# A change to a kernel

A Trainium2 kernel in raw Bass. Each change is traced through the code before it is run; then its result is given, and at the end why.

## The inputs

From the reference program:

~~~python
D_MODEL = 1024
BATCH = 1
SEQ = 256
DEPTH = 1
NORM_EPS = 1e-5
ATT_HEAD_DIM = 128
ATT_HEADS_PER_GROUP = 4
DILATED_GROUPS = ((128, 1), (512, 4), (2048, 16))
N_ATT_GROUPS = len(DILATED_GROUPS)
N_ATT_HEADS = N_ATT_GROUPS * ATT_HEADS_PER_GROUP
ATT_OUT_WIDTH = ATT_HEADS_PER_GROUP * ATT_HEAD_DIM
REL_BUCKETS = 32
REL_MAX_DIST = 2048
RET_HEADS = 4
RET_DK = 128
RET_DV = 256
RET_CHUNK = 128
ROPE_BASE = 10000.0
PROJ_SPLITS = (
    N_ATT_HEADS * ATT_HEAD_DIM, N_ATT_HEADS * ATT_HEAD_DIM, N_ATT_HEADS * ATT_HEAD_DIM,
    RET_HEADS * RET_DK, RET_HEADS * RET_DK,
    RET_HEADS * RET_DV, RET_HEADS * RET_DV,
    D_MODEL, D_MODEL,
)
PROJ_WIDTH = sum(PROJ_SPLITS)
PROJ_OFFSETS = tuple(int(v) for v in np.cumsum(PROJ_SPLITS)[:-1])
N_EXPERTS = 32
TOP_K = 4
D_EXPERT = 1024
SWIGLU_LIMIT = 7.0
SWIGLU_ALPHA = 1.702
MOE_BLOCK = 256
kernel_name = "hybrid_dilated_retention_moe_block"
_drawn_inputs = setup_inputs
def setup_inputs(seed: int = 0) -> dict:
    key = jax.random.key(seed)
    ks = jax.random.split(key, 16)
    D = D_MODEL
    nrm = jax.random.normal
    ret_w = RET_HEADS * RET_DV
    return {
        "x": nrm(ks[0], (BATCH, SEQ, D), jnp.float32),
        "norm_mix_g": 1.0 + 0.02 * nrm(ks[1], (DEPTH, D), jnp.float32),
        "w_in": nrm(ks[2], (DEPTH, D, PROJ_WIDTH), jnp.float32) * D ** -0.5,
        "rel_bias": 0.5 * nrm(ks[3], (REL_BUCKETS, N_ATT_HEADS), jnp.float32),
        "w_att_branch": nrm(ks[4], (DEPTH, ATT_OUT_WIDTH, D), jnp.float32) * ATT_OUT_WIDTH ** -0.5,
        "w_ret_branch": nrm(ks[5], (DEPTH, ret_w, D), jnp.float32) * ret_w ** -0.5,
        "w_out": nrm(ks[6], (DEPTH, D, D), jnp.float32) * D ** -0.5,
        "norm_ffn_g": 1.0 + 0.02 * nrm(ks[7], (DEPTH, D), jnp.float32),
        "w_router": nrm(ks[8], (DEPTH, D, N_EXPERTS), jnp.float32) * D ** -0.5,
        "b_router": 0.01 * nrm(ks[9], (DEPTH, N_EXPERTS), jnp.float32),
        "w1": nrm(ks[10], (DEPTH, N_EXPERTS, D, 2 * D_EXPERT), jnp.float32) * D ** -0.5,
        "b1": 0.01 * nrm(ks[11], (DEPTH, N_EXPERTS, 2 * D_EXPERT), jnp.float32),
        "w2": nrm(ks[12], (DEPTH, N_EXPERTS, D_EXPERT, D), jnp.float32) * D_EXPERT ** -0.5,
        "b2": 0.01 * nrm(ks[13], (DEPTH, N_EXPERTS, D), jnp.float32),
        "norm_final_g": 1.0 + 0.02 * nrm(ks[14], (D,), jnp.float32),
    }
def setup_inputs(seed=0):
    import zlib
    import numpy as np
    out = dict(_drawn_inputs(seed))
    spreads = {}
    factors = {'b1': 8.0, 'b2': 8.0, 'norm_final_g': 2.874}
    for name, (base, spread) in spreads.items():
        noise = np.random.default_rng([zlib.crc32(name.encode()), seed]).standard_normal(out[name].shape)
        drawn = base * np.exp(spread * noise) if base else spread * noise
        out[name] = jnp.asarray(drawn.astype(out[name].dtype))
    for name, factor in factors.items():
        out[name] = (out[name] * factor).astype(out[name].dtype)
    return out
~~~

## The kernel

This version passes the check below. Parts that the changes do not touch are left out, as marked.

~~~python
from contextlib import ExitStack
import numpy as np
import concourse.bass as bass
from concourse import mybir
ALU = mybir.AluOpType
ACT = mybir.ActivationFunctionType
AX = mybir.AxisListType
F32 = mybir.dt.float32
F32R = mybir.dt.float32r
BF16 = mybir.dt.bfloat16
I32 = mybir.dt.int32
U32 = mybir.dt.uint32
P = 128
D = 1024
T = 256
KC = D // P
TT = T // P
EPS = 1e-5
HALF = 512
SLOTS = 4
GROUPS = 3
N_ATT_HEADS = SLOTS * GROUPS
WINDOWS = ((128, 1), (512, 4), (2048, 16))
ATT_SCALE = 128.0 ** -0.5
REL_BUCKETS, REL_MAX_DIST = 32, 2048
MASKED = -1.0e30
RH = 4
DV = 256
N_EXP = 32
TOP_K = 4
F = 1024
CAP = 64
FQ = F // P
LIMIT = 7.0
ALPHA = 1.702
MAX_EXTRA = 16
W1_UNITS = 4
W1_ROWS = KC // W1_UNITS
W2_UNITS = 2
W2_ROWS = FQ // W2_UNITS
BIAS_ROWS = 3 * N_EXP
GROUP_COLS = [0, 512, 1024, 1536, 2048, 2560, 4608, 5120,
              3072, 3584, 4096, 5632, 6144, 6656, 7168,
              7680, 8192, 8704, 9216]
N_GROUPS = len(GROUP_COLS)
QK_GROUPS = 8
W_BUFS = 2
UNITS = 4
LAST_UNIT = N_GROUPS * UNITS
def host_constants():
# ... lines 51 to 65 left out
    before = (p[:, None] < p[None, :]).astype(f)
    ones = np.ones((P, P), f)
    slot = np.tile(np.arange(CAP, dtype=f), (P, 2))
# ... lines 69 to 81 left out
    item = np.tile((P - np.arange(P, dtype=f)), (1, 1))
    e_of = np.tile(np.arange(N_EXP, dtype=f), (P, 1))
    return {"c_early": early, "c_lasting": lasting, "c_decay": decay, "c_onehot": onehot,
            "c_mask": mask, "c_item": item, "c_expert": e_of}
def hybrid_block_kernel(nc, x_in, g_mix, w_in, rel_bias, w_att, w_ret, w_out, g_ffn, w_router, b_router,
                        w1, b1, w2, b2, g_final, c_early, c_lasting, c_decay, c_onehot, c_mask, c_item,
                        c_expert, out):
    with ExitStack() as ctx:
        def sb(name, shape, dt=F32):
            return ctx.enter_context(nc.sbuf_tensor(name, shape, dt))
        def sem(name):
            return ctx.enter_context(nc.semaphore(name))
        ps = ctx.enter_context(nc.psum_tensor("ps", [P, 8, HALF], F32))
        psf = ps[:, :, :].rearrange("p b n -> p (b n)")
        def bank(b, n=1):
            return psf[:, b * HALF:(b + n) * HALF]
        w1_ring = sb("w1_ring", [P, KC, 2 * F])
# ... lines 99 to 103 left out
               for b in range(W_BUFS)]
        w_parts = nc.alloc_sbuf_tensor_at("w_parts", [P, UNITS, 2, 2, HALF], F32R, offset=w1_ring_end - 4 * UNITS * 4 * HALF)
        xb = sb("xb", [P, TT, D])
        hT_lo = nc.alloc_sbuf_tensor_at("hT_lo", [P, KC, T], F32R, offset=nc.sbuf_base - 4 * TT * D)
        A_QK = sb("A_QK", [P, 8192 + 2048])
        mergedT_lo = nc.alloc_sbuf_tensor_at("mergedT_lo", [P, KC, T], F32R, offset=nc.sbuf_base - 4 * 10240)
        A_W = sb("A_W", [P, 8192])
        hT_hi = nc.alloc_sbuf_tensor_at("hT_hi", [P, KC, T], F32R, offset=nc.sbuf_base - 4 * 8192 + 4 * 5120)
        A_PT = sb("A_PT", [P, 2304])
        mergedT_hi = nc.alloc_sbuf_tensor_at("mergedT_hi", [P, KC, T], F32R, offset=nc.sbuf_base - 4 * 2304)
        gr = sb("gr", [P, TT, D])
        attT = sb("attT", [P, SLOTS, T])
        gain = sb("gain", [P, D])
# ... lines 117 to 148 left out
        st = w2_flat[:, 6400:7936].rearrange("p (h i) -> p h i", h=RH)
        rtmp = w2_flat[:, 4096:5120]
        wret = w2_flat.rearrange("p (k n) -> p k n", k=KC)
        chosen = A_QK[:, 0:TT * TOP_K * N_EXP].rearrange("p (t j e) -> p t j e", t=TT, j=TOP_K)
        weighed = A_QK[:, 512:512 + TT * TOP_K * N_EXP].rearrange("p (t j e) -> p t j e", t=TT, j=TOP_K)
        mask_f = A_QK[:, 1024:1088].rearrange("p (t e) -> p t e", t=TT)
        xT = A_QK[:, 2048:4096].rearrange("p (t k q) -> p t k q", t=TT, k=KC)
        xs = A_QK[:, 4096:7168].bitcast(BF16).rearrange("p (s t d) -> p s t d", s=3, t=TT)
        junk = A_QK[:, 7168:8192]
        xg = A_W[:, 0:2048].rearrange("p (t d) -> p t d", t=TT)
        rest = A_W[:, 2048:4096].rearrange("p (t d) -> p t d", t=TT)
        x2 = A_W[:, 6144:8192].rearrange("p (t d) -> p t d", t=TT)
        posm = A_QK[:, 8192:8448].rearrange("p (t c) -> p t c", t=TT)
        gates = A_QK[:, 8448:8704].rearrange("p (t c) -> p t c", t=TT)
        top = A_QK[:, 8704:8960]
        ids = top[:, 16:32].rearrange("p (t j) -> p t j", t=TT)
        gexp = top[:, 96:104].rearrange("p (t j) -> p t j", t=TT)
        gden = top[:, 104:106]
        lowest = top[:, 106:108].rearrange("p (t j) -> p t j", t=TT)
        sel = A_W[:, 0:CAP // 2].bitcast(BF16)
        XT = A_W[:, 2048:2560].rearrange("p (k s) -> p k s", k=KC)
        gl = A_W[:, 2560:3072]
        ul = A_W[:, 3072:3584]
        sg = A_W[:, 3584:4096]
        act_sb = A_W[:, 4096:4608]
        actT = A_W[:, 4608:5120]
        y_sb = A_W[:, 5120:5632]
        sc_w = A_W[:, 5632:5632 + T]
        s_w = A_QK[:, 9216:9472].rearrange("p (t s) -> p t s", t=TT)
        s_one = A_QK[:, 9472:9536].bitcast(BF16).rearrange("p (t s) -> p t s", t=TT)
        bias = bias_sb[0:BIAS_ROWS, :]
        bias_f = w2_flat[0:BIAS_ROWS, 4096:7168]
        lists = A_QK[0:1, 9600:9728]
        list_i = lists.bitcast(I32)
        mask_bf = sb("mask_bf", [P, TT, N_EXP], BF16)
        scratch = nc.dram_tensor("bias_scratch", (N_ATT_HEADS, 384), F32, kind="Internal").ap()
        ssq, rstd = small[:, 0:2], small[:, 2:4]
# ... lines 186 to 192 left out
        ssq2 = small[:, 112:116]
# ... lines 194 to 255 left out
        s_x2 = sem("residual_ready")
        s_x2sq = sem("residual_squares_summed")
        s_r2 = sem("residual_scales_ready")
        s_xg = sem("residual_gained")
        s_res = sem("residual_in_psum")
# ... lines 261 to 266 left out
        s_lg = sem("logits_done")
# ... lines 268 to 277 left out
        s_scattered = sem("scattered")
# ... lines 279 to 305 left out
                self.swe = sem(f"{name}_scatter_stored")
                self.chain = sem(f"{name}_vector_steps")
        main, extra = Steps("main"), Steps("extra")
        def load_w1(sp, s, e, u):
            rows = W1_ROWS * P
            src = w1[bass.ds(e, 1), u * rows:(u + 1) * rows, :].rearrange("e (p j) n -> p (e j) n", j=W1_ROWS)
            sp.dma_start(w1_ring[:, u * W1_ROWS:(u + 1) * W1_ROWS, :], src).then_inc(s.w1[u], 16)
        def load_w2(sp, s, e, u):
            rows = W2_ROWS * P
            src = w2[bass.ds(e, 1), u * rows:(u + 1) * rows, :].rearrange("e (p j) n -> p (e j) n", j=W2_ROWS)
            sp.dma_start(w2_ring[:, u * W2_ROWS:(u + 1) * W2_ROWS, :], src).then_inc(s.w2[u], 16)
        def rows_of(view):
            return view.rearrange("p (b q) -> p b q", q=P)
        def turned(view):
            return rows_of(view)[:, :, ::-1]
        def by_unit_row(view):
            return view.rearrange("q (u p j) -> q u j p", p=P, j=W1_ROWS)
        def in_unit_rows(view):
            return view.rearrange("q (u j p) -> q u j p", p=P, j=W1_ROWS)
        HALVES = [(t, h, slice(h * HALF, (h + 1) * HALF)) for t in range(TT) for h in range(2)]
        def unit_views(u):
            raw = win[u // UNITS % W_BUFS][:, 2 * (u % UNITS):2 * (u % UNITS) + 2, :]
            return raw, w_parts[:, u % UNITS, 0], w_parts[:, u % UNITS, 1]
        def wout_views(k):
            parts = w_parts[:, k % UNITS, :, :, :].rearrange("p m a n -> p m (a n)")
            return wout[:, k, :], parts[:, 0], parts[:, 1]
        block = ctx.enter_context(nc.Block())
        @block.sync
        def _(sp):
# ... lines 335 to 338 left out
            def load_win(g):
                if g >= W_BUFS:
                    sp.wait_ge(s_wl, UNITS * (g - W_BUFS + 1))
                for half in range(2):
                    src = w_in[half * HALF:(half + 1) * HALF, GROUP_COLS[g]:GROUP_COLS[g] + HALF]
                    sp.dma_start(win[g % W_BUFS][:, 4 * half:4 * half + 4, :],
                                 src.rearrange("(k p) n -> p k n", p=P)).then_inc(s_win[g % W_BUFS][half], 16)
            for g in range(17):
                load_win(g)
# ... lines 348 to 365 left out
            load_win(18)
            sp.dma_start(wout[:, 0:5, :], w_out[0:5 * P, :].rearrange("(k p) n -> p k n", p=P)).then_inc(s_wouta, 16)
            sp.wait_ge(s_wl, UNITS * 18)
            load_w1(sp, main, 0, 1)
            sp.wait_ge(s_wl, LAST_UNIT)
            load_w1(sp, main, 0, 0)
            sp.wait_ge(s_wu, LAST_UNIT)
            for t in range(TT):
                sp.dma_start(xb[:, t, :], x_in[t * P:(t + 1) * P, :]).then_inc(s_x[t], 16)
            sp.dma_start(wout[:, 5:8, :], w_out[5 * P:D, :].rearrange("(k p) n -> p k n", p=P)).then_inc(s_woutb, 16)
            sp.wait_ge(s_br, 4)
            for u in range(W2_UNITS):
                load_w2(sp, main, 0, u)
            sp.wait_ge(s_wo, TT)
            for u in range(2, W1_UNITS):
                load_w1(sp, main, 0, u)
            with sp.Fori(1, N_EXP) as e:
                for u in range(W1_UNITS):
                    sp.wait_ge(main.w1_used, e * W1_UNITS - (W1_UNITS - 1 - u))
                    load_w1(sp, main, e, u)
                for u in range(W2_UNITS):
                    sp.wait_ge(main.w2_used, e * W2_UNITS - (W2_UNITS - 1 - u))
                    load_w2(sp, main, e, u)
            sp.wait_ge(main.w1_used, N_EXP * W1_UNITS)
            sp.wait_ge(main.w2_used, N_EXP * W2_UNITS)
            sp.wait_ge(s_table, 1)
            n = sp.value_load(list_i[0:1, 0:1], min_val=0, max_val=MAX_EXTRA)
            with sp.If(n > 0):
                with sp.Fori(0, n) as i:
                    sp.wait_ge(s_scattered, i + N_EXP + 1)
                    e = sp.value_load(list_i[0:1, bass.ds(i + 32, 1)], min_val=0, max_val=N_EXP - 1)
                    for u in range(W1_UNITS):
                        load_w1(sp, extra, e, u)
                    for u in range(W2_UNITS):
                        load_w2(sp, extra, e, u)
            for t in range(TT):
# ... lines 402 to 407 left out
        def _(pool):
            pool.wait_ge(s_last, 16)
            pool.tensor_copy(before_bf[:, :], lasting[:, P:2 * P]).then_inc(s_bf, 1)
            pool.tensor_copy(ones_bf[:, :], lasting[:, 2 * P:3 * P]).then_inc(s_bf, 1)
            pool.memset(warm, 1.0).then_inc(s_bf, 1)
            pool.wait_ge(s_bload, 96)
            for c in range(3):
                cols = slice(c * D, (c + 1) * D)
                if c:
                    pool.wait_ge(s_bias, 4 * c)
                pool.tensor_copy(bias[:, cols], bias_f[:, cols]).then_inc(s_bias, 1)
                for part in (1, 2):
                    rows = slice(part * N_EXP, (part + 1) * N_EXP)
                    pool.wait_ge(s_bias, 4 * c + part)
                    pool.tensor_tensor(bias_f[rows, cols], bias_f[rows, cols], bias[rows, cols], ALU.subtract)\
                        .then_inc(s_rest_b, 1)
                    pool.wait_ge(s_rest_b, 3 * c + part)
                    pool.tensor_copy(bias[rows, cols], bias_f[rows, cols]).then_inc(s_bias, 1)
                rows = slice(2 * N_EXP, 3 * N_EXP)
                pool.wait_ge(s_bias, 4 * c + 3)
                pool.tensor_tensor(bias_f[rows, cols], bias_f[rows, cols], bias[rows, cols], ALU.subtract)\
                    .then_inc(s_rest_b, 1)
                pool.wait_ge(s_rest_b, 3 * c + 3)
                pool.tensor_copy(bias[rows, cols], bias_f[rows, cols]).then_inc(s_bias, 1)
            pool.wait_ge(s_bias, 12)
            pool.wait_ge(s_gain, 32)
            def gain_residual(t):
                for h in range(2):
                    pool.wait_ge(s_x2, 2 * t + h + 1)
                    cols = slice(h * HALF, (h + 1) * HALF)
                    pool.tensor_tensor(in_unit_rows(xg[:, t, cols]), in_unit_rows(x2[:, t, cols]),
                                       by_unit_row(gain[:, cols]), ALU.mult).then_inc(s_xg, 1)
            def second_rest(n, t, h):
                cols = slice(h * HALF, (h + 1) * HALF)
                pool.wait_ge(s_mid, n + 1)
                pool.tensor_tensor(rest[:, t, cols], rest[:, t, cols], xs[:, 1, t, cols], ALU.subtract)\
                    .then_inc(s_rest2, 1)
            gain_residual(0)
            gain_residual(1)
            second_rest(0, 0, 0)
            second_rest(1, 0, 1)
            second_rest(2, 1, 0)
            pool.memset(sc_w, 0.0).then_inc(main.swe, 1)
            pool.memset(y_sb, 0.0).then_inc(main.ye, 1)
            pool.wait_ge(s_gain, 48)
            pool.wait_ge(s_lhalf, 1)
            pool.tensor_tensor(xb[:, 1, HALF:D], junk[:, 0:HALF], gain[:, HALF:D], ALU.mult).then_inc(s_finp, 1)
        @block.scalar
        def _(act):
            def store_projection(g):
# ... lines 458 to 462 left out
                elif g < 8:
                    act.activation(A_QK[:, g * 1024:(g + 1) * 1024], bank(b, 2), ACT.Copy).then_inc(s_proje, 1)
                elif g < 11:
                    act.activation(vA[:, :, (g - 8) * HALF:(g - 7) * HALF], ps[:, b:b + 2, :], ACT.Copy).then_inc(s_proje, 1)
                elif g < 13:
                    act.activation(vR[:, :, (g - 11) * HALF:(g - 10) * HALF], ps[:, b:b + 2, :], ACT.Copy).then_inc(s_proje, 1)
                elif g < 15:
                    act.activation(gr[:, :, (g - 13) * HALF:(g - 12) * HALF], ps[:, b:b + 2, :], ACT.Silu).then_inc(s_proje, 1)
                else:
                    to = (gateA, gateR)[(g - 15) // 2][:, 4 * ((g - 15) % 2):4 * ((g - 15) % 2) + 4, :]
                    act.activation(to.rearrange("p c t -> p (c t)"), bank(b, 2), ACT.Sigmoid).then_inc(s_proje, 1)
            def high(u):
                raw, hi, _ = unit_views(u)
                act.wait_ge(s_win[u // UNITS % W_BUFS][u % UNITS // 2], 16 * (u // UNITS // W_BUFS + 1))
                if u >= UNITS:
                    act.wait_ge(s_wu, u - UNITS + 1)
                act.activation(hi, raw, ACT.Copy).then_inc(s_wh, 1)
            def store_and_split(g):
                for u in range(UNITS - 1):
                    high(UNITS * (g + 1) + u)
                store_projection(g)
                high(UNITS * (g + 1) + UNITS - 1)
# ... lines 485 to 515 left out
            def exps(s):
                act.wait_ge(s_max, s + 1)
                act.activation(probs[:, s % 2, :, 0:P], probs[:, s % 2, :, 0:P], ACT.Exp,
                               bias=negmax[:, 2 * s:2 * s + 1], accum_out=denom[:, 2 * s:2 * s + 1]).then_inc(s_exp, 1)
                act.activation(probs[:, s % 2, :, P:384], probs[:, s % 2, :, P:384], ACT.Exp,
                               bias=negmax[:, 2 * s + 1:2 * s + 2],
                               accum_out=denom[:, 2 * s + 1:2 * s + 2]).then_inc(s_exp, 1)
            def store_pt(s):
                for g in range(GROUPS):
                    act.wait_ge(s_pt, GROUPS * s + g + 1)
                    if s >= 2:
                        act.wait_ge(s_pv, s - 1)
                    act.activation(ptb[:, s % 2, g, :], ps[:, 4 + g, 0:384], ACT.Copy).then_inc(s_pte, 1)
# ... lines 529 to 550 left out
            def high_out(k):
                raw, hi, _ = wout_views(k)
                act.wait_ge(*((s_wouta, 16) if k < 5 else (s_woutb, 16)))
                act.wait_ge(s_wu, LAST_UNIT + k - UNITS + 1)
                act.activation(hi, raw, ACT.Copy).then_inc(s_wh, 1)
# ... lines 556 to 563 left out
            def square(n):
                t, h, cols = HALVES[n]
                act.wait_ge(s_x2, n + 1)
                if n:
                    act.wait_ge(s_x2sq, n)
                act.activation(junk[:, 0:HALF], x2[:, t, cols], ACT.Square, accum_out=ssq2[:, n:n + 1])\
                    .then_inc(s_x2sq, 1)
            def high_part(n):
                t, h, cols = HALVES[n]
                act.wait_ge(s_xg, n + 1)
                act.wait_ge(s_r2, t + 1)
                act.activation(xs[:, 0, t, cols], xg[:, t, cols], ACT.Copy, scale=rstd[:, t:t + 1]).then_inc(s_hi, 1)
            def middle_part(n):
                t, h, cols = HALVES[n]
                act.wait_ge(s_rest, n + 1)
                act.activation(xs[:, 1, t, cols], rest[:, t, cols], ACT.Copy).then_inc(s_mid, 1)
            def low_part(n):
                t, h, cols = HALVES[n]
                act.wait_ge(*((s_rest2, n + 1) if n < 3 else (s_rest2v, 1)))
                act.activation(xs[:, 2, t, cols], rest[:, t, cols], ACT.Copy).then_inc(s_lo, 1)
            def root(t):
                act.wait_ge(s_ms2, t + 1)
                act.activation(rstd[:, t:t + 1], rstd[:, t:t + 1], ACT.Sqrt, scale=1.0 / D).then_inc(s_root2, 1)
# ... lines 587 to 608 left out
            for t in range(TT):
                act.activation(by_unit_row(bank(4 + 2 * t, 2)), in_unit_rows(x2[:, t, :]), ACT.Copy).then_inc(s_res, 1)
            act.wait_ge(s_tk, 1)
            for t in range(TT):
                act.activation(gexp[:, t, :], top[:, 8 * t:8 * t + 4], ACT.Exp, bias=lowest[:, t, :],
                               accum_out=gden[:, t:t + 1]).then_inc(s_tke, 1)
            act.wait_ge(s_xg, 2 * TT)
            act.dma_start(gain[:, :], bass.AP(g_final.tensor, 0, [[0, P], [1, D]])).then_inc(s_gain, 16)
            def store_x(s, i):
                act.wait_ge(s.gathered, i + 1)
                act.activation(XT.rearrange("p k s -> p (k s)"), bank(2), ACT.Copy).then_inc(s.x, 1)
            def sigmoid(s, i):
                act.wait_ge(s.g, i + 1)
                act.activation(sg, gl, ACT.Sigmoid, scale=ALPHA).then_inc(s.sig, 1)
            def store_act_low(s, i):
                act.wait_ge(s.at, i * 2 + 1)
                act.activation(actT[:, 0:256], ps[:, 2, 0:256], ACT.Copy).then_inc(s.at_lo, 1)
            store_x(main, 0)
            with act.Fori(0, N_EXP - 1) as i:
# ... lines 628 to 637 left out
            with act.If(n > 0):
                with act.Fori(0, n) as i:
                    store_x(extra, i)
                    sigmoid(extra, i)
                    store_act_low(extra, i)
                act.wait_ge(s_scattered, n + N_EXP + 1)
                act.activation(warm, warm, ACT.Copy)
            act.wait_ge(s_scattered, N_EXP + 1)
            act.activation(junk, bank(4, 2), ACT.Square, accum_out=ssum[:, 0:1]).then_inc(s_lsq, 1)
            for n, t in enumerate((1, 0)):
                act.wait_ge(s_lms, n + 1)
                act.activation(ssum[:, t:t + 1], ssum[:, t:t + 1], ACT.Sqrt).then_inc(s_lroot, 1)
            act.wait_ge(s_lr, 1)
            act.wait_ge(s_lsq, 1)
            act.activation(junk[:, 0:HALF], bank(7), ACT.Copy, scale=ssum[:, 1:2]).then_inc(s_lhalf, 1)
        @block.tensor
        def _(pe):
            def transposes(src, first_bank, done):
                for c in range(KC):
                    for t in range(TT):
                        o = (c % 2) * T + t * P
                        mm = pe.transpose(ps[:, first_bank + c // 2, o:o + P], src[:, t, c * P:(c + 1) * P], ident)
                    if c % 2:
                        mm.then_inc(done, 1)
# ... lines 662 to 692 left out
            def rotate_pairs():
                pe.wait_ge(s_early, 16)
                pe.wait_ge(s_proje, 8)
                for i in range(2):
                    for h in range(RH):
                        mm = pe.matmul(psf[:, 4 * HALF + (4 * i + h) * T:4 * HALF + (4 * i + h + 1) * T], rot,
                                       qk[:, 6 + i, h, :], start=True, stop=True)
                    mm.then_inc(s_rotm, 1)
            def scores(s):
                if s == 0:
                    pe.wait_ge(s_rotd, 3)
                else:
                    pe.wait_ge(s_pte, GROUPS * s)
                for g in range(GROUPS):
                    pe.matmul(psf[:, 4 * HALF + g * T:4 * HALF + (g + 1) * T], qk[:, g, s, P:T], qk[:, 3 + g, s, :],
                              start=True, stop=True)
                for g in range(GROUPS):
                    mm = pe.matmul(ps[:, 6, g * P:(g + 1) * P], qk[:, g, s, 0:P], qk[:, 3 + g, s, 0:P],
                                   start=True, stop=True)
                mm.then_inc(s_sc, 1)
            def transpose_probs(s):
                pe.wait_ge(s_norm, TT * (s + 1))
                for g in range(GROUPS):
                    for n, (tile, k) in enumerate(((0, 0), (1, 0), (1, 1))):
                        mm = pe.transpose(ps[:, 4 + g, n * P:(n + 1) * P],
                                          probs[:, s % 2, g, (tile + k) * P:(tile + k + 1) * P], ident)
                    mm.then_inc(s_pt, 1)
# ... lines 720 to 733 left out
            def ret_scores():
                pe.wait_ge(s_rotd, 4)
                pe.wait_ge(s_pte, GROUPS * SLOTS)
                for h in range(RH):
                    if h == 3:
                        pe.wait_ge(s_pve, 3)
                    pe.matmul(ps[:, 4 + h, 0:T], qk[:, 7, h, 0:P], qk[:, 6, h, :], start=True, stop=True)
                    pe.matmul(ps[:, 4 + h, T:384], qk[:, 7, h, P:T], qk[:, 6, h, P:T], start=True, stop=True)\
                        .then_inc(s_rs, 1)
# ... lines 743 to 803 left out
            def add_out(k, t):
                mh, ml = mergedT_hi[:, k, t * P:(t + 1) * P], mergedT_lo[:, k, t * P:(t + 1) * P]
                for half in range(2):
                    o = bank(4 + 2 * t + half)
                    wh, wl = w_parts[:, k % UNITS, 0, half, :], w_parts[:, k % UNITS, 1, half, :]
                    pe.matmul(o, mh, wh, start=(k == 0), stop=False)
                    pe.matmul(o, mh, wl, start=False, stop=False)
                    mm = pe.matmul(o, ml, wh, start=False, stop=(k == KC - 1))
                return mm
            def transpose_x2(t):
                for h in range(2):
                    pe.wait_ge(s_x2, 2 * t + h + 1)
                    for c in range(4):
                        k = 4 * h + c
                        mm = pe.transpose(ps[:, 2 * t + h, c * P:(c + 1) * P], x2[:, t, k * P:(k + 1) * P], ident)
                    mm.then_inc(s_xt, 1)
            def logits(t):
                pe.wait_ge(s_xte, 2 * t + 2)
                for k in range(KC):
                    mm = pe.matmul(ps[:, t, 0:N_EXP], xT[:, t, k, :], wr_sb[:, k, :],
                                   start=(k == 0), stop=(k == KC - 1))
                mm.then_inc(s_lg, 1)
# ... lines 826 to 850 left out
            pe.matmul(ps[:, 3, 64:96], ones_bf[:, :], mask_bf[:, 1, :], start=False, stop=True).then_inc(s_pos, 1)
            def gather(s, i):
                pe.wait_ge(s.slots, i + 1)
                for k in range(KC):
                    for part in range(3):
                        for t in range(TT):
                            mm = pe.matmul(ps[:, 2, k * CAP:(k + 1) * CAP], xs[:, part, t, k * P:(k + 1) * P],
                                           s_one[:, t, :], start=(part == 0 and t == 0), stop=(part == 2 and t == 1))
                mm.then_inc(s.gathered, 1)
            def hidden(s, i):
                pe.wait_ge(s.x, i + 1)
                for k in range(KC):
                    if k % W1_ROWS == 0:
                        pe.wait_ge(s.w1[k // W1_ROWS], i * 16 + 16)
                    for c in range(4):
                        o = ps[CAP * (c % 2):CAP * (c % 2) + CAP, c // 2, :]
                        mm = pe.matmul(o, XT[:, k, :], w1_ring[:, k, c * HALF:(c + 1) * HALF],
                                       start=(k == 0), stop=(k == KC - 1))
                    if k % W1_ROWS == W1_ROWS - 1:
                        mm.then_inc(s.w1_used, 1)
                    if k == W1_ROWS - 1:
                        pe.wait_ge(s.sel, i + 1)
                        for c in range(4):
                            o = ps[CAP * (c % 2):CAP * (c % 2) + CAP, c // 2, :]
                            pe.matmul(o, sel[0:BIAS_ROWS, :], bias[:, c * HALF:(c + 1) * HALF], start=False, stop=False)
            def transpose_act(s, i):
                pe.wait_ge(s.act, i + 1)
                for j in range(4):
                    mm = pe.transpose(ps[:, 2 + j // 2, (j % 2) * P:(j % 2 + 1) * P], act_sb[:, j * P:(j + 1) * P], ident)
                    if j % 2:
                        mm.then_inc(s.at, 1)
            def transpose_slots(s, i):
                pe.wait_ge(s.wslots, i + 1)
                pe.wait_ge(s.at_lo, i + 1)
                for t in range(TT):
                    mm = pe.transpose(ps[:, 2, t * P:(t + 1) * P], s_w[:, t, :], ident)
                mm.then_inc(s.sw, 1)
            def project_down(s, i):
                pe.wait_ge(s.at_lo, i + 1)
                pe.wait_ge(s.at_hi, i + 1)
                for c in range(2):
                    pe.matmul(ps[CAP * c:CAP * c + CAP, 3, :], sel[0:BIAS_ROWS, :],
                              bias[:, 2 * F + c * HALF:2 * F + (c + 1) * HALF], start=True, stop=False)
                for q in range(FQ):
                    if q % W2_ROWS == 0:
                        pe.wait_ge(s.w2[q // W2_ROWS], i * 16 + 16)
                    for c in range(2):
                        lhs = actT[:, (q % 4) * P + (q // 4) * CAP:(q % 4) * P + (q // 4) * CAP + CAP]
                        mm = pe.matmul(ps[CAP * c:CAP * c + CAP, 3, :], lhs, w2_ring[:, q, c * HALF:(c + 1) * HALF],
                                       start=False, stop=(q == FQ - 1))
                    if q % W2_ROWS == W2_ROWS - 1:
                        mm.then_inc(s.w2_used, 1)
                    if q == W2_ROWS - 1:
                        transpose_slots(s, i)
            def scatter(s, i):
                pe.wait_ge(s.ye, i + 1)
                pe.wait_ge(s.swe, i + 1)
                for t in range(TT):
                    for c in range(2):
                        rows = slice(CAP * c, CAP * c + CAP)
                        mm = pe.matmul(bank(4 + 2 * t + c), sc_w[rows, t * P:(t + 1) * P], y_sb[rows, :], start=False,
                                       stop=True, skip_group_check=True)
                mm.then_inc(s_scattered, 1)
            pe.wait_ge(s_lo, 2 * TT)
            gather(main, 0)
            pe.wait_ge(s_bias, 12)
            with pe.Fori(0, N_EXP - 1) as i:
                hidden(main, i)
                pe.wait_ge(main.swe, i + 1)
                gather(main, i + 1)
                pe.wait_ge(s_res, TT)
                scatter(main, i)
                pe.wait_ge(main.x, i + 2)
                transpose_act(main, i)
                project_down(main, i)
            hidden(main, N_EXP - 1)
            scatter(main, N_EXP - 1)
            transpose_act(main, N_EXP - 1)
            project_down(main, N_EXP - 1)
            scatter(main, N_EXP)
            pe.wait_ge(s_table, 1)
            n = pe.value_load(list_i[0:1, 0:1], min_val=0, max_val=MAX_EXTRA)
            with pe.If(n > 0):
                with pe.Fori(0, n) as i:
                    gather(extra, i)
                    hidden(extra, i)
                    transpose_act(extra, i)
                    project_down(extra, i)
                    scatter(extra, i)
        @block.vector
        def _(dve):
            chain = [0]
            def link(ins):
                chain[0] += 1
                ins.then_inc(s_dve, 1)
                dve.wait_ge(s_dve, chain[0])
            def root_mean_square():
                dve.wait_ge(s_sq, TT)
                dve.tensor_scalar(rstd, ssq, 1.0 / D, EPS, ALU.mult, ALU.add).then_inc(s_ms, 1)
                dve.wait_ge(s_root, 1)
                link(dve.reciprocal(rstd, rstd))
            def low(u):
                raw, hi, lo = unit_views(u)
                dve.wait_ge(s_wh, u + 1)
                dve.tensor_tensor(lo, raw, hi.bitcast(F32), ALU.subtract).then_inc(s_wl, 1)
# ... lines 956 to 1007 left out
            def softmax_scales(s):
                dve.wait_ge(s_exp, 2 * s + 2)
                link(dve.reciprocal(rden[:, 2 * s:2 * s + 2], denom[:, 2 * s:2 * s + 2]))
                for t, keys in enumerate((slice(0, P), slice(P, 384))):
                    dve.tensor_scalar(probs[:, s % 2, :, keys], probs[:, s % 2, :, keys],
                                      rden[:, 2 * s + t:2 * s + t + 1], None, ALU.mult).then_inc(s_norm, 1)
            def store_att(s):
                dve.wait_ge(s_pv, s + 1)
                dve.tensor_copy(turned(attT[:, s, :]), rows_of(ps[:, 7, 0:T])).then_inc(s_pve, 1)
# ... lines 1017 to 1033 left out
            def ret_head(t, h):
                return psf[:, (4 + 2 * t) * HALF + h * DV:(4 + 2 * t) * HALF + (h + 1) * DV]
# ... lines 1036 to 1067 left out
            def low_out(k):
                raw, hi, lo = wout_views(k)
                dve.wait_ge(s_wh, LAST_UNIT + k + 1)
                dve.tensor_tensor(lo, raw, hi.bitcast(F32), ALU.subtract).then_inc(s_wl, 1)
# ... lines 1072 to 1088 left out
            def residual(t):
                dve.wait_ge(s_x[t], 32)
                dve.wait_ge(s_wo, t + 1)
                for h in range(2):
                    cols = slice(h * HALF, (h + 1) * HALF)
                    dve.tensor_tensor(in_unit_rows(x2[:, t, cols]), by_unit_row(xb[:, t, cols]),
                                      by_unit_row(bank(4 + 2 * t + h)), ALU.add).then_inc(s_x2, 1)
            def residual_scale(t):
                dve.wait_ge(s_x2sq, 2 * t + 2)
                dve.tensor_scalar(rstd[:, t:t + 1], ssq2[:, 2 * t:2 * t + 1], ssq2[:, 2 * t + 1:2 * t + 2], D * EPS, ALU.add,
                                  ALU.add).then_inc(s_ms2, 1)
                dve.wait_ge(s_root2, t + 1)
                dve.reciprocal(rstd[:, t:t + 1], rstd[:, t:t + 1]).then_inc(s_r2, 1)
                dve.wait_ge(s_r2, t + 1)
            def first_rest(n):
                t, h, cols = HALVES[n]
                dve.wait_ge(s_hi, n + 1)
                dve.scalar_tensor_tensor(rest[:, t, cols], xg[:, t, cols], rstd[:, t:t + 1], xs[:, 0, t, cols],
                                         ALU.mult, ALU.subtract).then_inc(s_rest, 1)
# ... lines 1108 to 1145 left out
            def slots(s, i, col):
                for t in range(TT):
                    last = dve.tensor_scalar(s_one[:, t, :], slot_ids[:, 0:CAP], posm[:, t, bass.ds(col, 1)], None,
                                             ALU.is_equal)
                last.then_inc(s.slots, 1)
# ... lines 1151 to 1188 left out
            def gated_slots(s, i, col):
                for t in range(TT):
                    last = dve.tensor_scalar(s_w[:, t, :], slot_ids, posm[:, t, bass.ds(col, 1)],
                                             gates[:, t, bass.ds(col, 1)], ALU.is_equal, ALU.mult)
                last.then_inc(s.wslots, 1)
            def choose_bias(s, col):
                dve.tensor_scalar(sel[0:BIAS_ROWS, :], lasting[0:BIAS_ROWS, 2 * P:2 * P + CAP],
                                  own[0:BIAS_ROWS, bass.ds(col, 1)], None, ALU.mult).then_inc(s.sel, 1)
            def activate(s, i):
                dve.wait_ge(s.w1_used, i * W1_UNITS + W1_UNITS)
                dve.tensor_scalar(gl, bank(0), LIMIT, None, ALU.min).then_inc(s.g, 1)
                dve.tensor_scalar(ul, bank(1), LIMIT, -LIMIT, ALU.min, ALU.max).then_inc(s.chain, 1)
                dve.wait_ge(s.chain, i * 2 + 1)
                dve.wait_ge(s.g, i + 1)
                dve.scalar_tensor_tensor(ul, ul, 1.0, gl, ALU.add, ALU.mult).then_inc(s.chain, 1)
                dve.wait_ge(s.chain, i * 2 + 2)
                dve.wait_ge(s.sig, i + 1)
                dve.tensor_tensor(act_sb.rearrange("s (j p) -> s j p", j=W2_ROWS),
                                  ul.rearrange("s (p j) -> s j p", j=W2_ROWS),
                                  sg.rearrange("s (p j) -> s j p", j=W2_ROWS), ALU.mult).then_inc(s.act, 1)
            def store_act_high(s, i):
                dve.wait_ge(s.at, i * 2 + 2)
                dve.tensor_copy(actT[:, 256:512], ps[:, 3, 0:256]).then_inc(s.at_hi, 1)
            def store_y(s, i):
                dve.wait_ge(s.w2_used, i * W2_UNITS + W2_UNITS)
                dve.tensor_copy(y_sb, bank(3)).then_inc(s.ye, 1)
            def store_scatter(s, i):
                dve.wait_ge(s.sw, i + 1)
                dve.tensor_copy(sc_w, ps[:, 2, 0:T]).then_inc(s.swe, 1)
            dve.wait_ge(s_res, TT)
            choose_bias(main, 0)
            with dve.Fori(0, N_EXP) as i:
# ... lines 1221 to 1226 left out
                store_y(main, i)
                choose_bias(main, i + 1)
            n = dve.value_load(list_i[0:1, 0:1], min_val=0, max_val=MAX_EXTRA)
            dve.wait_ge(s_scattered, N_EXP + 1)
            with dve.If(n > 0):
                dve.wait_ge(main.sel, N_EXP + 1)
                with dve.Fori(0, n) as i:
# ... lines 1234 to 1238 left out
                    store_act_high(extra, i)
                    store_scatter(extra, i)
                    store_y(extra, i)
                dve.wait_ge(s_scattered, n + N_EXP + 1)
                dve.memset(lists[0:1, 64:65], 0.0)
            for h in range(2):
                last = dve.bn_stats(last_bns[:, h, :], bank(6 + h))
# ... lines 1246 to 1260 left out
_INS = ["x", "norm_mix_g", "w_in", "rel_bias", "w_att_branch", "w_ret_branch", "w_out", "norm_ffn_g",
        "w_router", "b_router", "w1", "b1", "w2", "b2", "norm_final_g"]
def kernel(**inputs):
# ... lines 1264 to 1269 left out
    def declare(name, a):
        arrays[name] = a
        args.append(nc.dram_tensor(name, a.shape, _mybir.dt.from_np(a.dtype), kind="ExternalInput").ap())
# ... lines 1273 to 1279 left out
    args.append(nc.dram_tensor("out_0", (T, D), F32, kind="ExternalOutput").ap())
# ... lines 1281 to 1284 left out
~~~

## The check

Each version is built for the chip and then run in the instruction-level simulator with its race detector on. The run must end, and the outputs must be finite and agree with the reference within bounds. A version can fail by a data race, a semaphore race, a deadlock, NaN or inf, wrong values, a read of memory that it has not written, or a refusal by the build. The simulator fills memory that was never written with NaN and refuses most reads of bytes that still belong to an earlier tile. The race detector takes semaphore waits and drains, with what follows from them, as order. Queue order serves between TensorE's matmuls and transposes, except in the row-tile case below; on another engine it does not order a compute instruction's write after an earlier compute instruction's read, whatever the distance. It also counts as data races, when nothing orders them, two engines on one PSUM bank and 32-partition quadrant, reads included; two matmuls from different row tiles of one tiling mode into one bank and quadrant; and two Pool instructions in which different Q7 cores both read or both write the same 16 partitions, the cores being counted from each operand's start partition. A wait on an engine's compute instruction covers its earlier compute instructions. Most reads of SBUF or PSUM bytes last written under another tensor's name are refused, padding included.

## Change 1, to the kernel above

~~~diff
--- before.py
+++ after.py
@@ -104,12 +104,15 @@
                for b in range(W_BUFS)]
         w_parts = nc.alloc_sbuf_tensor_at("w_parts", [P, UNITS, 2, 2, HALF], F32R, offset=w1_ring_end - 4 * UNITS * 4 * HALF)
         xb = sb("xb", [P, TT, D])
+        ahead1 = nc.alloc_sbuf_tensor_at("ahead1", [P, W1_ROWS, 2 * F], F32, offset=nc.sbuf_base - 4 * TT * D)
         hT_lo = nc.alloc_sbuf_tensor_at("hT_lo", [P, KC, T], F32R, offset=nc.sbuf_base - 4 * TT * D)
         A_QK = sb("A_QK", [P, 8192 + 2048])
+        ahead2 = nc.alloc_sbuf_tensor_at("ahead2", [P, W1_ROWS, 2 * F], F32, offset=nc.sbuf_base - 4 * 10240 + 4 * 2048)
         mergedT_lo = nc.alloc_sbuf_tensor_at("mergedT_lo", [P, KC, T], F32R, offset=nc.sbuf_base - 4 * 10240)
         A_W = sb("A_W", [P, 8192])
         hT_hi = nc.alloc_sbuf_tensor_at("hT_hi", [P, KC, T], F32R, offset=nc.sbuf_base - 4 * 8192 + 4 * 5120)
         A_PT = sb("A_PT", [P, 2304])
+        ahead0 = nc.alloc_sbuf_tensor_at("ahead0", [P, W1_ROWS, 2 * F], F32, offset=nc.sbuf_base - 4 * 2304)
         mergedT_hi = nc.alloc_sbuf_tensor_at("mergedT_hi", [P, KC, T], F32R, offset=nc.sbuf_base - 4 * 2304)
         gr = sb("gr", [P, TT, D])
         attT = sb("attT", [P, SLOTS, T])
@@ -149,37 +152,38 @@
         st = w2_flat[:, 6400:7936].rearrange("p (h i) -> p h i", h=RH)
         rtmp = w2_flat[:, 4096:5120]
         wret = w2_flat.rearrange("p (k n) -> p k n", k=KC)
-        chosen = A_QK[:, 0:TT * TOP_K * N_EXP].rearrange("p (t j e) -> p t j e", t=TT, j=TOP_K)
-        weighed = A_QK[:, 512:512 + TT * TOP_K * N_EXP].rearrange("p (t j e) -> p t j e", t=TT, j=TOP_K)
-        mask_f = A_QK[:, 1024:1088].rearrange("p (t e) -> p t e", t=TT)
         xT = A_QK[:, 2048:4096].rearrange("p (t k q) -> p t k q", t=TT, k=KC)
-        xs = A_QK[:, 4096:7168].bitcast(BF16).rearrange("p (s t d) -> p s t d", s=3, t=TT)
-        junk = A_QK[:, 7168:8192]
+        squares = A_QK[:, 4096:4096 + HALF]
+        xs = A_QK[:, 6144:9216].bitcast(BF16).rearrange("p (s t d) -> p s t d", s=3, t=TT)
+        junk = A_QK[:, 9216:10240]
         xg = A_W[:, 0:2048].rearrange("p (t d) -> p t d", t=TT)
         rest = A_W[:, 2048:4096].rearrange("p (t d) -> p t d", t=TT)
         x2 = A_W[:, 6144:8192].rearrange("p (t d) -> p t d", t=TT)
-        posm = A_QK[:, 8192:8448].rearrange("p (t c) -> p t c", t=TT)
-        gates = A_QK[:, 8448:8704].rearrange("p (t c) -> p t c", t=TT)
-        top = A_QK[:, 8704:8960]
+        chosen = A_W[:, 4096:4096 + TT * TOP_K * N_EXP].rearrange("p (t j e) -> p t j e", t=TT, j=TOP_K)
+        weighed = A_W[:, 4352:4352 + TT * TOP_K * N_EXP].rearrange("p (t j e) -> p t j e", t=TT, j=TOP_K)
+        posm = A_W[:, 4608:4864].rearrange("p (t c) -> p t c", t=TT)
+        gates = A_W[:, 4864:5120].rearrange("p (t c) -> p t c", t=TT)
+        top = A_W[:, 5120:5376]
+        s_w = A_W[:, 5376:5632].rearrange("p (t s) -> p t s", t=TT)
+        s_one = A_W[:, 5632:5696].bitcast(BF16).rearrange("p (t s) -> p t s", t=TT)
+        mask_f = A_W[:, 5696:5760].rearrange("p (t e) -> p t e", t=TT)
+        lists = A_W[0:1, 5760:5888]
+        list_i = lists.bitcast(I32)
         ids = top[:, 16:32].rearrange("p (t j) -> p t j", t=TT)
         gexp = top[:, 96:104].rearrange("p (t j) -> p t j", t=TT)
         gden = top[:, 104:106]
         lowest = top[:, 106:108].rearrange("p (t j) -> p t j", t=TT)
         sel = A_W[:, 0:CAP // 2].bitcast(BF16)
-        XT = A_W[:, 2048:2560].rearrange("p (k s) -> p k s", k=KC)
-        gl = A_W[:, 2560:3072]
-        ul = A_W[:, 3072:3584]
-        sg = A_W[:, 3584:4096]
-        act_sb = A_W[:, 4096:4608]
-        actT = A_W[:, 4608:5120]
-        y_sb = A_W[:, 5120:5632]
-        sc_w = A_W[:, 5632:5632 + T]
-        s_w = A_QK[:, 9216:9472].rearrange("p (t s) -> p t s", t=TT)
-        s_one = A_QK[:, 9472:9536].bitcast(BF16).rearrange("p (t s) -> p t s", t=TT)
+        sc_w = A_W[:, 256:256 + T]
+        XT = A_W[:, 512:1024].rearrange("p (k s) -> p k s", k=KC)
+        gl = A_W[:, 1024:1536]
+        ul = A_W[:, 1536:2048]
+        sg = A_W[:, 2048:2560]
+        act_sb = A_W[:, 2560:3072]
+        actT = A_W[:, 3072:3584]
+        y_sb = A_W[:, 3584:4096]
         bias = bias_sb[0:BIAS_ROWS, :]
         bias_f = w2_flat[0:BIAS_ROWS, 4096:7168]
-        lists = A_QK[0:1, 9600:9728]
-        list_i = lists.bitcast(I32)
         mask_bf = sb("mask_bf", [P, TT, N_EXP], BF16)
         scratch = nc.dram_tensor("bias_scratch", (N_ATT_HEADS, 384), F32, kind="Internal").ap()
         ssq, rstd = small[:, 0:2], small[:, 2:4]
@@ -306,10 +310,15 @@
                 self.swe = sem(f"{name}_scatter_stored")
                 self.chain = sem(f"{name}_vector_steps")
         main, extra = Steps("main"), Steps("extra")
-        def load_w1(sp, s, e, u):
+        def ring_unit(slot):
+            return w1_ring[:, slot * W1_ROWS:(slot + 1) * W1_ROWS, :]
+        FIRST_TILES = [ring_unit(3), ring_unit(0), ring_unit(1), ring_unit(2)]
+        SECOND_TILES = [ahead0[:, :, :], ahead1[:, :, :], ahead2[:, :, :], ring_unit(3)]
+        RING_TILES = [ring_unit(u) for u in range(W1_UNITS)]
+        def load_w1(sp, s, e, u, tiles=RING_TILES):
             rows = W1_ROWS * P
             src = w1[bass.ds(e, 1), u * rows:(u + 1) * rows, :].rearrange("e (p j) n -> p (e j) n", j=W1_ROWS)
-            sp.dma_start(w1_ring[:, u * W1_ROWS:(u + 1) * W1_ROWS, :], src).then_inc(s.w1[u], 16)
+            sp.dma_start(tiles[u], src).then_inc(s.w1[u], 16)
         def load_w2(sp, s, e, u):
             rows = W2_ROWS * P
             src = w2[bass.ds(e, 1), u * rows:(u + 1) * rows, :].rearrange("e (p j) n -> p (e j) n", j=W2_ROWS)
@@ -366,9 +375,9 @@
             load_win(18)
             sp.dma_start(wout[:, 0:5, :], w_out[0:5 * P, :].rearrange("(k p) n -> p k n", p=P)).then_inc(s_wouta, 16)
             sp.wait_ge(s_wl, UNITS * 18)
-            load_w1(sp, main, 0, 1)
+            load_w1(sp, main, 0, 2, FIRST_TILES)
             sp.wait_ge(s_wl, LAST_UNIT)
-            load_w1(sp, main, 0, 0)
+            load_w1(sp, main, 0, 1, FIRST_TILES)
             sp.wait_ge(s_wu, LAST_UNIT)
             for t in range(TT):
                 sp.dma_start(xb[:, t, :], x_in[t * P:(t + 1) * P, :]).then_inc(s_x[t], 16)
@@ -377,9 +386,28 @@
             for u in range(W2_UNITS):
                 load_w2(sp, main, 0, u)
             sp.wait_ge(s_wo, TT)
-            for u in range(2, W1_UNITS):
-                load_w1(sp, main, 0, u)
-            with sp.Fori(1, N_EXP) as e:
+            load_w1(sp, main, 0, 0, FIRST_TILES)
+            load_w1(sp, main, 0, 3, FIRST_TILES)
+            load_w1(sp, main, 1, 0, SECOND_TILES)
+            sp.wait_ge(s_x2, 2 * TT)
+            load_w1(sp, main, 1, 1, SECOND_TILES)
+            sp.wait_ge(s_x2sq, 2 * TT)
+            sp.wait_ge(s_lg, TT)
+            load_w1(sp, main, 1, 2, SECOND_TILES)
+            sp.wait_ge(main.w1_used, 1)
+            load_w1(sp, main, 1, 3, SECOND_TILES)
+            for u in range(3):
+                sp.wait_ge(main.w1_used, u + 2)
+                load_w1(sp, main, 2, u)
+            for u in range(W2_UNITS):
+                sp.wait_ge(main.w2_used, u + 1)
+                load_w2(sp, main, 1, u)
+            sp.wait_ge(main.w1_used, 2 * W1_UNITS)
+            load_w1(sp, main, 2, 3)
+            for u in range(W2_UNITS):
+                sp.wait_ge(main.w2_used, W2_UNITS + u + 1)
+                load_w2(sp, main, 2, u)
+            with sp.Fori(3, N_EXP) as e:
                 for u in range(W1_UNITS):
                     sp.wait_ge(main.w1_used, e * W1_UNITS - (W1_UNITS - 1 - u))
                     load_w1(sp, main, e, u)
@@ -392,7 +420,7 @@
             n = sp.value_load(list_i[0:1, 0:1], min_val=0, max_val=MAX_EXTRA)
             with sp.If(n > 0):
                 with sp.Fori(0, n) as i:
-                    sp.wait_ge(s_scattered, i + N_EXP + 1)
+                    sp.wait_ge(s_scattered, i + N_EXP)
                     e = sp.value_load(list_i[0:1, bass.ds(i + 32, 1)], min_val=0, max_val=N_EXP - 1)
                     for u in range(W1_UNITS):
                         load_w1(sp, extra, e, u)
@@ -447,8 +475,6 @@
             second_rest(0, 0, 0)
             second_rest(1, 0, 1)
             second_rest(2, 1, 0)
-            pool.memset(sc_w, 0.0).then_inc(main.swe, 1)
-            pool.memset(y_sb, 0.0).then_inc(main.ye, 1)
             pool.wait_ge(s_gain, 48)
             pool.wait_ge(s_lhalf, 1)
             pool.tensor_tensor(xb[:, 1, HALF:D], junk[:, 0:HALF], gain[:, HALF:D], ALU.mult).then_inc(s_finp, 1)
@@ -566,7 +592,7 @@
                 act.wait_ge(s_x2, n + 1)
                 if n:
                     act.wait_ge(s_x2sq, n)
-                act.activation(junk[:, 0:HALF], x2[:, t, cols], ACT.Square, accum_out=ssq2[:, n:n + 1])\
+                act.activation(squares, x2[:, t, cols], ACT.Square, accum_out=ssq2[:, n:n + 1])\
                     .then_inc(s_x2sq, 1)
             def high_part(n):
                 t, h, cols = HALVES[n]
@@ -640,9 +666,9 @@
                     store_x(extra, i)
                     sigmoid(extra, i)
                     store_act_low(extra, i)
-                act.wait_ge(s_scattered, n + N_EXP + 1)
+                act.wait_ge(s_scattered, n + N_EXP)
                 act.activation(warm, warm, ACT.Copy)
-            act.wait_ge(s_scattered, N_EXP + 1)
+            act.wait_ge(s_scattered, N_EXP)
             act.activation(junk, bank(4, 2), ACT.Square, accum_out=ssum[:, 0:1]).then_inc(s_lsq, 1)
             for n, t in enumerate((1, 0)):
                 act.wait_ge(s_lms, n + 1)
@@ -857,14 +883,14 @@
                             mm = pe.matmul(ps[:, 2, k * CAP:(k + 1) * CAP], xs[:, part, t, k * P:(k + 1) * P],
                                            s_one[:, t, :], start=(part == 0 and t == 0), stop=(part == 2 and t == 1))
                 mm.then_inc(s.gathered, 1)
-            def hidden(s, i):
+            def hidden(s, i, tiles=RING_TILES):
                 pe.wait_ge(s.x, i + 1)
                 for k in range(KC):
                     if k % W1_ROWS == 0:
                         pe.wait_ge(s.w1[k // W1_ROWS], i * 16 + 16)
                     for c in range(4):
                         o = ps[CAP * (c % 2):CAP * (c % 2) + CAP, c // 2, :]
-                        mm = pe.matmul(o, XT[:, k, :], w1_ring[:, k, c * HALF:(c + 1) * HALF],
+                        mm = pe.matmul(o, XT[:, k, :], tiles[k // W1_ROWS][:, k % W1_ROWS, c * HALF:(c + 1) * HALF],
                                        start=(k == 0), stop=(k == KC - 1))
                     if k % W1_ROWS == W1_ROWS - 1:
                         mm.then_inc(s.w1_used, 1)
@@ -914,20 +940,32 @@
             pe.wait_ge(s_lo, 2 * TT)
             gather(main, 0)
             pe.wait_ge(s_bias, 12)
-            with pe.Fori(0, N_EXP - 1) as i:
+            hidden(main, 0, FIRST_TILES)
+            gather(main, 1)
+            pe.wait_ge(s_res, TT)
+            pe.wait_ge(main.x, 2)
+            transpose_act(main, 0)
+            project_down(main, 0)
+            hidden(main, 1, SECOND_TILES)
+            pe.wait_ge(main.swe, 1)
+            gather(main, 2)
+            scatter(main, 0)
+            pe.wait_ge(main.x, 3)
+            transpose_act(main, 1)
+            project_down(main, 1)
+            with pe.Fori(2, N_EXP - 1) as i:
                 hidden(main, i)
-                pe.wait_ge(main.swe, i + 1)
+                pe.wait_ge(main.swe, i)
                 gather(main, i + 1)
-                pe.wait_ge(s_res, TT)
-                scatter(main, i)
+                scatter(main, i - 1)
                 pe.wait_ge(main.x, i + 2)
                 transpose_act(main, i)
                 project_down(main, i)
             hidden(main, N_EXP - 1)
-            scatter(main, N_EXP - 1)
+            scatter(main, N_EXP - 2)
             transpose_act(main, N_EXP - 1)
             project_down(main, N_EXP - 1)
-            scatter(main, N_EXP)
+            scatter(main, N_EXP - 1)
             pe.wait_ge(s_table, 1)
             n = pe.value_load(list_i[0:1, 0:1], min_val=0, max_val=MAX_EXTRA)
             with pe.If(n > 0):
@@ -1227,7 +1265,7 @@
                 store_y(main, i)
                 choose_bias(main, i + 1)
             n = dve.value_load(list_i[0:1, 0:1], min_val=0, max_val=MAX_EXTRA)
-            dve.wait_ge(s_scattered, N_EXP + 1)
+            dve.wait_ge(s_scattered, N_EXP)
             with dve.If(n > 0):
                 dve.wait_ge(main.sel, N_EXP + 1)
                 with dve.Fori(0, n) as i:
@@ -1239,7 +1277,7 @@
                     store_act_high(extra, i)
                     store_scatter(extra, i)
                     store_y(extra, i)
-                dve.wait_ge(s_scattered, n + N_EXP + 1)
+                dve.wait_ge(s_scattered, n + N_EXP)
                 dve.memset(lists[0:1, 64:65], 0.0)
             for h in range(2):
                 last = dve.bn_stats(last_bns[:, h, :], bank(6 + h))
~~~

### Trace

**Step 1. The hunks in order.**
- Allocations: `ahead1`, `ahead2`, `ahead0`, each [P, 2, 2048] F32 (4096 words per partition), are laid over `xb`/`A_QK`, `A_QK`, and `A_PT`/`gr`.
- Views: routing tables move from `A_QK` to `A_W[4096:5888]`; `xs`, `junk` and the expert scratch move; `squares` is new.
- `load_w1` gains a `tiles` list; semaphore `s.w1[u]` stays.
- SP: expert 0 uses `FIRST_TILES`, expert 1 `SECOND_TILES`, expert 2 the ring; the loop starts at 3.
- Extra-pass waits on `s_scattered` fall by one on SP, ACT and DVE.
- Pool: the memsets of `sc_w` and `y_sb` go, with one `main.swe` and one `main.ye` increment.
- ACT: `square` writes `squares`.
- PE: `hidden` takes `tiles`; two experts are peeled; scatter indices shift.

**Step 2. Where the new tiles lie.** `ahead0` covers `A_PT` (2304) plus 1792 words of `gr` (2048). `ahead1` covers `xb` (2048) plus `A_QK[0:2048]`. `ahead2` covers `A_QK[2048:6144]`. `xs` starts at 6144 and ends at 9216, where `junk` starts. The tiles do not overlap each other, and no SBUF is added.

**Step 3. Are the old owners finished when the tiles are written?** `ahead0` follows `sp.wait_ge(s_wo, TT)`, so `add_out` has read `mergedT_hi`, and the gated values behind it come earlier in the chain. `ahead1` follows `s_x2` at 4, so all four residual reads of `xb` are over, and `mergedT_lo` is covered by `s_wo`. `ahead2` follows `sp.wait_ge(s_x2sq, 2 * TT)` for `squares` and `sp.wait_ge(s_lg, TT)` for PE reads of `xT`. These lines close the memory order for the printed users. Whether an omitted view also lies in `A_PT` or `gr` is in lines left out.

**Step 4. The moved views.** `XT`, `gl`, `ul` and `sc_w` now fall in old `xg`, and `sg` through `y_sb` in old `rest`. The first `XT` store follows gather 0, which follows `pe.wait_ge(s_lo, 2 * TT)`; all four low parts come after the reads of `xg` and `rest`. `top` and `lists` end at 5888, below `x2` at 6144. No printed pair collides.

**Step 5. Do the scatter counts still match?** The calls are `scatter(main, 0)`, then i-1 for i = 2..30, giving 1..29, then 30 and 31: 32 calls, hence `s_scattered` = 32 = `N_EXP`. `scatter(i)` needs `ye` and `swe` at i+1, and the DVE stores now supply exactly one of each per expert. For i = 1, `scatter(main, 0)` precedes `project_down(main, 1)`, so the next `y_sb` and `sc_w` stores, gated on `w2_used` and `sw`, come after its reads. At i = 2 the loop waits `swe` at 2, the store of expert 1, before gather 3 rewrites bank 2. The counts agree.

**Step 6. Are the physical W1 slots freed before reuse?** Expert 0's units 0,1,2,3 sit in ring slots 3,0,1,2. Expert 1's unit 3 goes to slot 3 after `w1_used` reaches 1, which is expert 0's unit 0. Expert 2's units 0,1,2 go to slots 0,1,2 after counts 2,3,4, which free units 1,2,3. Expert 2's unit 3 waits for 8. From e = 3 the loop's first wait is 3*4-3 = 9, expert 2's first use. The bytes are handled correctly.

**Step 7. Are the semaphores freed as well?** The tile and the counter are now decoupled, because `load_w1` still says `.then_inc(s.w1[u], 16)`. Question: can two loads on one `main.w1[u]` be outstanding together? For u = 0, SP issues

`load_w1(sp, main, 0, 0, FIRST_TILES)`
`load_w1(sp, main, 0, 3, FIRST_TILES)`
`load_w1(sp, main, 1, 0, SECOND_TILES)`

with no wait between the first and third. Both raise `main.w1[0]` by 16. The PE's expert 0 wait is `pe.wait_ge(s.w1[k // W1_ROWS], i * 16 + 16)`, that is 16. Nothing requires the first load to have landed before the second contributes.

**Step 8. Could SP queue order settle it?** The Trainium skill's page on DMA says that a load's engines finish independently and that, for two DMAs in flight on one semaphore, a wait for the first's total can pass through the later one's early completions. It also says that completion is not FIFO per issuing engine. Issue on one SP queue therefore supplies no order between these increments.

**Step 9. The other units.** For u = 3, `w1_used` at 1 proves only that unit 0 of expert 0 was consumed; unit 3 may be outstanding. Expert 2's unit 0 is issued after `w1_used` reaches 2, while expert 1's `w1[0]` may be outstanding and PE's wait for 32 is ahead. The fault repeats.

**Step 10. Does the earlier kernel avoid this?** There, expert e's unit u waited on `w1_used` at 4e-3+u, which is the previous expert's use of that same unit. That use follows PE's wait on that same semaphore. So the prior increment of 16 was always complete and observed before the next one was issued. `load_win` keeps the same discipline through `s_wl`, with a separate semaphore for each half. The new prologue drops this relation.

**Step 11. W2 and deadlock.** `load_w2` for expert 1 waits `w2_used` 1 and 2, and for expert 2 waits 3 and 4, each the preceding use of that unit, so its semaphore is ordered. `hidden(main, 1)` needs tiles whose SP waits come from expert 0 or earlier, so no cycle shows. Expert 1's W2 loads wait on expert 0's `project_down`, which PE issues before `hidden(main, 1)`.

**Step 12. Weighing.** Destinations, slots and scatter counts trace clean. The unordered pair on `main.w1[0]` exists on every schedule as a missing ordering: the wait for 16 can be met by increments of either DMA. A data race on the weight tile could follow from it, but the semaphore fault is the origin and is met at expert 0's first `hidden`. The forecast is a report of a semaphore race.

Verdict before the run: it fails with a semaphore race (chance of passing: 7 in 100).

### Result

The version failed with a semaphore race.

~~~text
SemaphoreRace: PE (I-2960) waits for semaphore $192 main_w1_loaded0 >= 16, which can be met by SP (I-147) (incremented it to 16) and also by SP (I-149) (incremented it to 32): on hardware the wait may pass after either.
~~~

## Trying a fix

Step 7 found this fault and step 9 its repeats. `I-147` is the load of expert 0's unit 0, `I-149` expert 1's, and `I-2960` expert 0's wait for 16. SP must see each earlier load's full count before it reuses that semaphore.

~~~diff
--- before.py
+++ after.py
@@ -389,14 +389,19 @@
             load_w1(sp, main, 0, 0, FIRST_TILES)
             load_w1(sp, main, 0, 3, FIRST_TILES)
+            sp.wait_ge(main.w1[0], 16)
             load_w1(sp, main, 1, 0, SECOND_TILES)
             sp.wait_ge(s_x2, 2 * TT)
+            sp.wait_ge(main.w1[1], 16)
             load_w1(sp, main, 1, 1, SECOND_TILES)
             sp.wait_ge(s_x2sq, 2 * TT)
             sp.wait_ge(s_lg, TT)
+            sp.wait_ge(main.w1[2], 16)
             load_w1(sp, main, 1, 2, SECOND_TILES)
             sp.wait_ge(main.w1_used, 1)
+            sp.wait_ge(main.w1[3], 16)
             load_w1(sp, main, 1, 3, SECOND_TILES)
             for u in range(3):
                 sp.wait_ge(main.w1_used, u + 2)
+                sp.wait_ge(main.w1[u], 32)
                 load_w1(sp, main, 2, u)
             for u in range(W2_UNITS):
~~~

Each later increment now follows the increments that the PE's wait counts. The awaited loads were already issued, so the waits add no cycle. Expert 2's unit 3 is covered by `w1_used` at 8, and the loop keeps its old discipline. No semaphore or space is added. The remaining risk is a second fault behind the first, likely in users of the overlaid or moved views in lines left out. Chance of passing: 80 in 100.

The patched version passed the check.

The run confirms that the patched order ends the semaphore race and lets the check pass, though the patched version was not run on a chip. The patch cures the fault. The cause's "must see" is too strong: a load ordered after the PE's own wait on that semaphore would also be safe. Given up is the overlap of two loads of one unit, and each new wait also holds back SP's later loads. No single wait was tested alone.

## Why change 1 failed

For a wait for at least a count, an uncounted increment is safe if it is ordered after the wait, or after the increments that the wait counted. Expert 1's unit 0 load was ordered after neither. The Trainium skill's page on DMA says why issue order does not help: early engine completions of the later load can fill the earlier one's count.

Before the change, expert 1's unit 0 was issued only after `main.w1_used` reached 1, which followed PE's wait for 16.

The result on a chip could be wrong: PE could read a partly landed weight tile. The page reports stale data for this pattern; this kernel was not run on one.

The trace in hindsight. Steps 7 and 8 decided it: two loads on `main.w1[0]`, no wait between, and SP order that gives no completion order.

Step 9's further cases (unit 3 of expert 1, then expert 2's unit 0) were not reported by the run, but the code supports them, and it shows the same fault at expert 2's units 1 and 2. Expert 2's unit 3 was already ordered by its wait for `w1_used` at 8. The patched version orders them all, with a wait for 16 before each expert 1 load and for 32 before expert 2's units 0 to 2.

The patched version keeps the moved views, tile slots and scatter order, so its pass supports steps 2 to 6 and 11 in the simulator. Step 3 left open whether other views lie in `A_PT` and `gr`; the pass shows no conflict there.

To carry over. When a prefetch gets a new destination so that it can be issued earlier, check its completion semaphore as well as its bytes: if the new load is ordered neither after the wait for the earlier total nor after the increments which that wait counts, the wait is ambiguous.
